# A change to a kernel

A Trainium2 kernel in raw Bass. Each change is traced through the code before it is run; then its result is given, and at the end why.

## The inputs

From the reference program:

~~~python
D_MODEL = 1024
BATCH = 1
SEQ = 1024
DEPTH = 1
DEC_BATCH = 8
DEC_SEQ = 1
PAST_LEN = 8192
PAGE_SIZE = 128
HEAD_DIM = 64
D_MIX = D_MODEL
SSD_HEADS = 8
SSD_D = SSD_HEADS * HEAD_DIM
SSD_GROUPS = 2
SSD_HEADS_PER_GROUP = SSD_HEADS // SSD_GROUPS
SSD_STATE = 128
SSD_CONV = 4
SSD_CONV_CH = SSD_D + 2 * SSD_GROUPS * SSD_STATE
SSD_CHUNK = 128
NSA_HEADS = 8
NSA_KV_HEADS = 2
NSA_GQA = NSA_HEADS // NSA_KV_HEADS
NSA_D = NSA_HEADS * HEAD_DIM
KV_D = NSA_KV_HEADS * HEAD_DIM
CMP_BLOCK = 64
CMP_HIDDEN = 128
SEL_BLOCK = 64
TOP_N = 16
WINDOW = 512
Q_BLOCK = 128
ROT_DIM = HEAD_DIM // 4
ROPE_THETA = 500000.0
N_EXPERTS = 64
TOP_K = 6
N_EXPERT_GROUPS = 8
TOPK_GROUPS = 4
D_EXPERT = 256
D_SHARED = 256
ROUTED_SCALE = 2.5
MOE_BLOCK = 128
DEEPNORM_ALPHA = (2.0 * DEPTH) ** 0.25
DEEPNORM_BETA = (8.0 * DEPTH) ** -0.25
LN_EPS = 1e-5
RMS_EPS = 1e-5
NEG = -1e30
FORCED_SCORE = 1e4
D_IN = sum(IN_SIZES)
kernel_name = 'hymba_ssd_nsa_moe_deepnorm_step'
~~~

The reference program's inputs, by name, type and shape:

~~~text
x_prompt: float32 [1, 1024, 1024]
x_sample: float32 [8, 1, 1024]
cache_kv_cmp: float32 [1, 640, 128, 2, 2, 64]
cache_kv_sel: float32 [1, 640, 128, 2, 2, 64]
page_table: int32 [8, 64]
cache_kv_win: float32 [1, 8, 512, 2, 2, 64]
state_ssm: float32 [1, 8, 8, 64, 128]
state_conv: float32 [1, 8, 3, 1024]
emb_ln_g: float32 [1024]
emb_ln_b: float32 [1024]
w_in: float32 [1, 1024, 2848]
conv_w: float32 [1, 4, 1024]
conv_b: float32 [1, 1024]
dt_bias: float32 [1, 8]
a_log: float32 [1, 8]
d_skip: float32 [1, 8]
ssd_norm_w: float32 [1, 512]
cmp_pe: float32 [1, 2, 64, 64]
cmp_w1: float32 [1, 2, 64, 64, 128]
cmp_b1: float32 [1, 2, 128]
cmp_w2: float32 [1, 2, 128, 64]
cmp_b2: float32 [1, 2, 64]
w_out: float32 [1, 1024, 1024]
ln1_g: float32 [1, 1024]
ln1_b: float32 [1, 1024]
router_w: float32 [1, 1024, 64]
router_bias: float32 [1, 64]
exp_w_gate: float32 [1, 64, 1024, 256]
exp_w_up: float32 [1, 64, 1024, 256]
exp_w_down: float32 [1, 64, 256, 1024]
sh_w_gate: float32 [1, 1024, 256]
sh_w_up: float32 [1, 1024, 256]
sh_w_down: float32 [1, 256, 1024]
ln2_g: float32 [1, 1024]
ln2_b: float32 [1, 1024]
~~~

## The kernel

This version passes the check below. Parts that the changes do not touch are left out, as marked.

~~~python
from contextlib import ExitStack
import numpy as np
import concourse.bass as bass
from concourse import mybir
F32 = mybir.dt.float32
I32 = mybir.dt.int32
U32 = mybir.dt.uint32
ALU = mybir.AluOpType
ACT = mybir.ActivationFunctionType
AX = mybir.AxisListType
P = 128
D = 1024
DC = D // P
SEQ = 1024
NT = SEQ // P
NS = 8
NTOK = SEQ + NS
# ... lines 18 to 20 left out
HD = 64
NH = 8
GQA = 4
RH = 8
KV = 256
# ... lines 26 to 28 left out
SCALE = HD ** -0.5
# ... lines 30 to 39 left out
    def sb(name, shape, dt=F32):
        t = ctx.enter_context(nc.sbuf_tensor(name, shape, dt))
        return t
    k.ident = sb("ident", [P, P])
    k.mask_le = sb("mask_le", [P, P])
    k.ones = sb("ones", [P, P])
    k.gd = sb("gd", [P, NT + 1, 32])
    return k
def project(nc, k, d):
    with ExitStack() as ctx:
        def sb(name, shape, dt=F32):
            return ctx.enter_context(nc.sbuf_tensor(name, shape, dt))
        def ps(name, shape):
            return ctx.enter_context(nc.psum_tensor(name, shape, F32))
        def sem(name):
            k.sems.append(ctx.enter_context(nc.semaphore(name)))
            return k.sems[-1]
# ... lines 57 to 68 left out
        pT = ps("pT", [P, 2, 512])
# ... lines 70 to 192 left out
        def _(g):
# ... lines 194 to 206 left out
        def _(pe):
            pe.sem_inc(hT_in_psum, 1)
            pe.sem_inc(heads_in_psum, 1)
            pe.wait_ge(consts, 16 * 9)
            def tile(t, R):
                pe.wait_ge(xn_ready, t + 1)
                pe.wait_ge(heads_out, t + 1)
                for c in range(DC):
                    last = nc.tensor.transpose(pT[:, c // 4, (c % 4) * P:(c % 4) * P + R],
                                               xn[0:R, c * P:(c + 1) * P], k.ident[0:R, 0:R])
                last.then_inc(hT_in_psum, 1)
# ... lines 218 to 249 left out
                nc.tensor.transpose(pKV[:, P:P + R], st[0:R, 1536:1664],
                                    k.ident[0:R, 0:R]).then_inc(heads_in_psum, 1)
# ... lines 252 to 258 left out
        def _(act):
            for free in (heads_out, qr_out, q_out, wg_out, xbc_out, z_out, conv_taken):
                act.sem_inc(free, 1)
            act.sem_inc(z_stored, 16)
# ... lines 263 to 265 left out
            def tile(t, R, xbc_dst, first=False):
                act.wait_ge(hT_in_psum, t + 2)
                for i in range(2):
                    last = nc.scalar.copy(hT[:, i * 4:i * 4 + 4, 0:R],
                                          pT[:, i, :].rearrange("p (c r) -> p c r", r=P)[:, :, 0:R])
                last.then_inc(hT_ready, 1)
                act.wait_ge(qr_out, t + 2)
                nc.scalar.copy(st[0:R, 0:512], pQ[0:R, :]).then_inc(q_out, 1)
# ... lines 274 to 276 left out
                nc.scalar.copy(xbc_dst, pX[:, :, :].rearrange("p b (c r) -> p (b c) r", r=P)[:, :, 0:R]
                               ).then_inc(xbc_out, 1)
# ... lines 279 to 285 stand in the diff
                act.wait_ge(z_stored, t * 16 + 16)
                nc.scalar.activation(zst[0:R, :], pZ[0:R, :], ACT.Silu).then_inc(z_out, 1)
            tile(0, P, k.xbcT[:, :, 3:3 + P], first=True)
# ... lines 289 to 292 left out
    def sb(name, shape, dt=F32):
        return ctx.enter_context(nc.sbuf_tensor(name, shape, dt))
    k.qT, k.qrT = sb("qT", [P, 4, NTOK]), sb("qrT", [P, 4, NTOK])
# ... lines 296 to 299 left out
    def sb(name, shape, dt=F32):
        return ctx.enter_context(nc.sbuf_tensor(name, shape, dt))
# ... lines 302 to 309 left out
def ssd(nc, k, d):
    with ExitStack() as ctx:
        def sb(name, shape, dt=F32):
            return ctx.enter_context(nc.sbuf_tensor(name, shape, dt))
        def ps(name, shape):
            return ctx.enter_context(nc.psum_tensor(name, shape, F32))
        def sem(name):
            k.sems.append(ctx.enter_context(nc.semaphore(name)))
            return k.sems[-1]
# ... lines 319 to 338 left out
        hx, ys = sb("hx", [P, 4, P]), sb("ys", [P, 4, NS])
# ... lines 340 to 342 left out
        pX, pB, pS, pY1, pY2 = (ps(n, [P, 512]) for n in ("ssd_pX", "ssd_pB", "ssd_pS", "ssd_pY1", "ssd_pY2"))
# ... lines 344 to 346 left out
        staged, in_psum, d_ready, exp_ready, m_ready = sem("staged"), sem("chunk_in_psum"), sem("d_ready"), sem("exp_ready"), sem("m_ready")
# ... lines 348 to 354 left out
        def _(sp):
# ... lines 356 to 373 left out
            sp.dma_start(zt[0:NS], d["z_silu"][SEQ:NTOK]).then_inc(z_loaded, 16)
# ... lines 375 to 396 left out
            def stage(c, u):
                nc.gpsimd.tensor_copy(prs_[u][:], pr[:, bass.ds(c, 1)].rearrange("p a k h -> p (a k) h"))
                nc.gpsimd.tensor_copy(cs_[u][:], cv[:, :, bass.ds(c * P, P)])
                g.drain().then_inc(staged, 1)
# ... lines 401 to 665 left out
GP = 32
# ... lines 667 to 671 left out
def compress(nc, k, d):
    with ExitStack() as ctx:
        def sb(name, shape, dt=F32):
            return ctx.enter_context(nc.sbuf_tensor(name, shape, dt))
        def ps(name, shape):
            return ctx.enter_context(nc.psum_tensor(name, shape, F32))
        def sem(name):
            k.sems.append(ctx.enter_context(nc.semaphore(name)))
            return k.sems[-1]
# ... lines 681 to 735 left out
            def step(b, h, x, n, last):
                sp.wait_ge(pages_used[x], n + 1)
                load_pages(sp, b, h, x, SP_PAGES, pages_loaded)
            groups(sp, step)
        @block.gpsimd
        def _(g):
            g.wait_ge(pt_loaded, 16)
            def step(b, h, x, n, last):
                g.wait_ge(pages_used[x], n + 1)
                load_pages(g, b, h, x, POOL_PAGES, pool_pages_loaded)
# ... lines 746 to 753 left out
        def _(pe):
# ... lines 755 to 765 left out
            def layer2(b):
                pe.wait_ge(kv_copied, b + 1)
                for h in range(2):
                    pe.wait_ge(hid_ready[h], b + 2)
                    at = h * GP * 2
# ... lines 771 to 777 left out
            def step(b, h, x, n, last):
                pe.wait_ge(pages_loaded[x], n * direct + direct + (PROMPT_DMAS if x == PX else 0))
                pe.wait_ge(pool_pages_loaded[x], n * pool + pool)
                pe.wait_ge(hid_ready[h], b + 1)
                layer1(x, h, lambda c, kv: cached[x][:, c, kv], 4 * GP)
                if h == 0 and not (isinstance(b, int) and b == 0):
                    layer2(b - 1)
# ... lines 785 to 787 left out
        def _(act):
            act.sem_inc(hid_ready[0], 1)
            for x in range(NB - 1):
                act.sem_inc(pages_used[x], 1)
# ... lines 792 to 804 left out
            def step(b, h, x, n, last):
                act.wait_ge(pages_used[x], n + 2)
                act.wait_ge(kv_in_psum, b + 1)
                silu(h, GP)
                with (act.If(last) if last is not None else ExitStack()):
                    load_pages(act, b + 1 + h, 1 - h, x, ACT_PAGES, pages_loaded)
            groups(act, step)
        @block.vector
        def _(v):
# ... lines 814 to 832 left out
def attend(nc, k, d):
    with ExitStack() as ctx:
        def sb(name, shape, dt=F32):
            return ctx.enter_context(nc.sbuf_tensor(name, shape, dt))
        def ps(name, shape):
            return ctx.enter_context(nc.psum_tensor(name, shape, F32))
        def sem(name):
            k.sems.append(ctx.enter_context(nc.semaphore(name)))
            return k.sems[-1]
        V = [sb(f"v_rows{br}", [P, NT, P]) for br in range(2)]
        K = [k.kselT, k.kwinT]
        diag, oldest = sb("mask_diag", [P, P]), sb("mask_oldest", [P, P])
# ... lines 845 to 851 stand in the diff
        nm, L, r = sb("neg_max", [P, 4]), sb("row_sum", [P, 4]), sb("gate_over_sum", [P, 4])
        Pc, PcT = sb("cmp_probs", [P, NT, P]), sb("cmp_probsT", [P, NT, P])
        mc, lc = sb("cmp_max", [P, NT, 8]), sb("cmp_sum", [P, NT, 8])
        pS = [ps(f"att_pS{u}", [P, 2, 512]) for u in range(2)]
        pT = ps("att_pT", [P, 2, 512])
        pO = [ps(f"att_pO{u}", [P, 512]) for u in range(2)]
# ... lines 858 to 868 stand in the diff
        NC_ = 8
        def branch(j):
            return j // 2, j % 2
        def first_key(t, br):
# ... lines 873 to 894 stand in the diff
                             (spread, "spread16"), (slot, "slot_mask")):
# ... lines 896 to 900 left out
            sp.dma_start(d["x1"][NTOK:NTOK + P], zeros[:]).then_inc(filled, 16)
            sp.dma_start(d["acc"][NTOK:NTOK + P], zeros[:]).then_inc(filled, 16)
            for t in range(NT):
                sp.wait_ge(o_used, 16 * (t + 1) + 2)
                sp.dma_start(d["mix"][t * P:(t + 1) * P, 512:D], y[:, t]).then_inc(y_stored, 16)
            sp.wait_ge(y_stored, 16 * NT)
# ... lines 907 to 967 stand in the diff
                pe.wait_ge(pt_copied, c * 4 + (t * 16 + j + 1))
                for i in range(keys(t, br) // P):
                    mm = nc.tensor.transpose(pT[:, i // 4, (i % 4) * P:(i % 4 + 1) * P], Pr[j % 2][:, i * P:(i + 1) * P],
                                             k.ident[:])
                mm.then_inc(t_done, 1)
            def values(t, c, j):
                br, gr = branch(j)
                k0, n = first_key(t, br) // P, keys(t, br) // P
                unit = c * 4 + (t * 16 + j)
                pe.wait_ge(pt_copied, unit + 2)
                pe.wait_ge(o_used, unit + 1)
                for i in range(n):
                    mm = nc.tensor.matmul(pO[j % 2][:, 0:P], PT[j % 2][:, i], V[br][:, k0 + i], start=(i == 0), stop=(i == n - 1))
                mm.then_inc(pv_done, 1)
# ... lines 982 to 992 left out
            for t in range(NT):
                if t >= 2:
# ... lines 995 to 1002 stand in the diff
            v.memset(kbd[:], 0.0)
# ... lines 1004 to 1012 left out
            def softmax_max(t, c, j):
# ... lines 1014 to 1020 stand in the diff
                v.drain()
                nc.vector.tensor_reduce(nm[:, j:j + 1], S[:, 0:n], AX.X, ALU.max, negate=True).then_inc(max_ready, 1)
            def add_out(t, c, j):
                br, gr = branch(j)
# ... lines 1025 to 1031 stand in the diff
            v.wait_ge(c_scores, 1)
            hs = Pc[:].rearrange("p t (h j) -> p t h j", j=16)
# ... lines 1034 to 1053 left out
            nc.vector.tensor_copy(PcT[:], pT[:].rearrange("p a (b q) -> p (a b) q", q=P))
            v.drain().then_inc(c_turned_sb, 1)
            for t in range(NT):
# ... lines 1057 to 1064 stand in the diff
            act.sem_inc(exp_free, 2)
            def exp(t, c, j):
                br, gr = branch(j)
                n = keys(t, br)
                act.wait_ge(max_ready, c * 4 + (t * 16 + j + 1))
                nc.scalar.activation(Pr[j % 2][:, 0:n], pS[j % 2][:].rearrange("p a b -> p (a b)")[:, 0:n], ACT.Exp,
                                     bias=nm[:, j:j + 1], accum_out=L[:, j:j + 1])
                act.drain().then_inc(exp_done, 1)
                act.sem_inc(exp_free, 1)
            def turned(t, c, j):
                br, gr = branch(j)
                unit = c * 4 + (t * 16 + j)
                n = keys(t, br) // P
                act.wait_ge(t_done, unit + 1)
                act.wait_ge(pv_done, unit + 1)
                nc.scalar.copy(PT[j % 2][:].rearrange("p a b -> p (a b)")[:, 0:n * P],
# ... lines 1081 to 1088 stand in the diff
def sample(nc, k, d):
    with ExitStack() as ctx:
        def sb(name, shape, dt=F32):
            return ctx.enter_context(nc.sbuf_tensor(name, shape, dt))
        def ps(name, shape):
            return ctx.enter_context(nc.psum_tensor(name, shape, F32))
        def sem(name):
            k.sems.append(ctx.enter_context(nc.semaphore(name)))
            return k.sems[-1]
# ... lines 1098 to 1108 left out
        W = QR + 1
        tile = [sb(f"kv_piece{u}", [P, W, 2, 2, HD]) for u in range(2)]
        prod = sb("prod", [P, 4 * W * HD])
        S, m, M = sb("piece_S", [P, 2, 4, W]), sb("piece_m", [P, 2, 4]), sb("piece_M", [P, 2, 4])
# ... lines 1113 to 1115 left out
        lj, Mj, wj = sb("l_joined", [32, 2, 2]), sb("M_joined", [32, 2, 2]), sb("w_joined", [32, 2, 2])
# ... lines 1117 to 1124 left out
        local_max, max_turned, max_joined, max_spread, p_ready, pv_done = (
            sem(n) for n in ("local_max", "max_turned", "max_joined", "max_spread", "p_ready", "pv_done"))
        last_head, prod_used = sem("last_head_multiplied"), sem("prod_used")
        idx_ready, shifted, expd, new_rows, stored, y_ready = (
            sem(n) for n in ("idx_ready", "shifted", "expd", "new_rows", "smp_stored", "y8_ready"))
# ... lines 1130 to 1132 left out
        def _(sp):
# ... lines 1134 to 1138 left out
            sp.dma_start(d["kv_win_sample"][:, 511, :], d["kv_win_all"][SEQ:NTOK]).then_inc(stored, 16)
# ... lines 1140 to 1152 left out
            sp.dma_start(d["mix"][SEQ:NTOK, 512:D], y.rearrange("p a b c -> p (a b c)")).then_inc(stored, 16)
            sp.wait_ge(stored, 48)
        @block.gpsimd
        def _(g):
            def gather(n):
                u = (n + 1) % 2
                if n:
                    g.wait_ge(pv_done, n)
                g.indirect_dma_start(tile[u][:, 0:QR].rearrange("p r a h e -> p (r a h e)"), None, d["cache_kv_sel"],
                                     bass.IndirectOffsetOnAxis(idx[:, n:n + 1], 0)).then_inc(gathered[u], 16)
# ... lines 1163 to 1181 left out
        def _(pe):
# ... lines 1183 to 1192 left out
            nc.tensor.transpose(pC[0:64, 0:P], sA[:], k.ident[:]).then_inc(pe_, 1)
# ... lines 1194 to 1197 left out
            nc.tensor.transpose(pC[:, 2 * P:2 * P + 64], sP[:], k.ident[0:64, 0:64]).then_inc(pe_, 1)
# ... lines 1199 to 1203 left out
            for b in range(NS):
                for gr in range(2):
                    at = b * 8 + gr * 4
# ... lines 1207 to 1212 left out
            for n, sel in enumerate(PIECES):
                hs, u, rows = (2, 0, QR + 1) if sel is None else (1, n % 2, QR)
                pe.wait_ge(local_max, n + 1)
                nc.tensor.transpose(pM[0:4 * hs, 0:P], m[:, 0:hs].rearrange("p h c -> p (h c)"), k.ident[:]).then_inc(max_turned, 1)
                pe.wait_ge(max_joined, n + 1)
                nc.tensor.transpose(pM[:, P:P + 4 * hs], mtx[0:4 * hs].rearrange("p a b -> p (a b)"),
                                    k.ident[0:4 * hs, 0:4 * hs]).then_inc(max_spread, 1)
# ... lines 1220 to 1228 left out
                mm.then_inc(pv_done, 1)
            pe.wait_ge(dve, 6)
            for c in range(4):
                for gr in range(2):
                    at = (c * 2 + gr) * HD
# ... lines 1234 to 1237 left out
        def _(act):
            act.wait_ge(shifted, 1)
            nc.scalar.activation(sP[:], sP[:], ACT.Exp, scale=SCALE, accum_out=st1[:, 1:2])
            act.drain().then_inc(expd, 1)
# ... lines 1242 to 1250 stand in the diff
            v.wait_ge(pe_, 1)
# ... lines 1252 to 1269 left out
            v.wait_ge(expd, 1)
# ... lines 1271 to 1314 left out
            def piece(n, u, heads, rows):
                hs = len(heads)
# ... lines 1317 to 1365 left out
            v.wait_ge(pv_done, len(PIECES))
# ... lines 1367 to 1376 left out
            v.wait_ge(expd, len(PIECES) + 2)
# ... lines 1378 to 1404 left out
NE, TOPK, NGRP, KGRP = 64, 6, 8, 4
NBLK = (NTOK * TOPK + NE * (P - 1)) // P + 1
MIN_BLK = NTOK * TOPK // P
FE = 256
def alloc_routing(nc, ctx, k):
    def sb(name, shape, dt=F32):
        return ctx.enter_context(nc.sbuf_tensor(name, shape, dt))
    k.toks = sb("slot_token", [P, P], I32)
    k.slot_w = sb("slot_weight", [P, NBLK])
    k.plan = sb("block_plan", [1, P], I32)
def route(nc, k, d):
    with ExitStack() as ctx:
        def sb(name, shape, dt=F32):
            return ctx.enter_context(nc.sbuf_tensor(name, shape, dt))
        def ps(name, shape):
            return ctx.enter_context(nc.psum_tensor(name, shape, F32))
        def sem(name):
            k.sems.append(ctx.enter_context(nc.semaphore(name)))
            return k.sems[-1]
# ... lines 1424 to 1428 left out
        acc = sb("acc_tile", [P, D])
        mT, xT = sb("mixT", [P, DC, P]), sb("x1T", [P, DC, P])
        hs, eg, hT = sb("sh_h", [P, FE]), sb("sh_e", [P, FE]), sb("sh_hT", [P, 2, P])
        stats, mv, rstd = sb("stats1", [P, 2, 6]), sb("mv1", [P, 2]), sb("rstd1", [P, 2])
        mhalf, eps = sb("mhalf1", [P, 1]), sb("eps1", [P, 1])
        sc_, bi = sb("scores", [P, NE]), sb("biased", [P, NE])
# ... lines 1435 to 1438 left out
        oh, ohw = sb("choice_oh", [P, TOPK, NE]), sb("choice_prod", [P, TOPK, NE])
        ws = sb("w_sum", [P, 2])
# ... lines 1441 to 1455 stand in the diff
        pR, pH = pRH[:, 0:P], pRH[:, P:3 * P]
        consts, mix_loaded, xr_loaded, mix_in_psum, mixT_ready, proj_done, in_used = (
            sem(n) for n in ("r_consts", "mix_loaded", "xr_loaded", "mix_in_psum", "mixT_ready", "proj_done", "in_used"))
        stats_ready, rstd_ready, x1_ready, x1_in_psum, x1T_ready, router_done, gu_done = (
# ... lines 1460 to 1470 stand in the diff
            step(-1, -1, 1, P, P, None)
            with eng.Fori(0, NT // 2 - 1) as i:
                for u in range(2):
                    step(i * 2 + u, i, u, P, P, P)
            step(NT - 2, NT // 2 - 1, 0, NS, P, P)
            step(NT - 1, NT // 2 - 1, 1, None, NS, P)
            step(NT, NT // 2, 0, None, None, NS)
        @block.sync
        def _(sp):
            def step(t, i, u, Rm, Rx, Rh):
                if Rm:
                    sp.wait_ge(mix_in_psum, t + 3)
                    sp.dma_start(mx[0:Rm], d["mix"][bass.ds(t * P + 2 * P, Rm)]).then_inc(mix_loaded, 16)
                    sp.wait_ge(in_used, t + 3)
                    sp.dma_start(xr[0:Rm], d["xres"][bass.ds(t * P + 2 * P, Rm)]).then_inc(xr_loaded, 16)
                if Rx:
                    sp.wait_ge(x1_ready, t + 2)
                    sp.dma_start(d["x1"][bass.ds(t * P + P, Rx)], xs[1 - u][0:Rx]).then_inc(x1_stored[1 - u], 16)
                if Rh:
                    sp.wait_ge(acc_ready, t + 2)
                    sp.dma_start(d["acc"][bass.ds(t * P, Rh)], acc[0:Rh]).then_inc(acc_stored, 16)
            step(-2, -1, 0, P, None, None)
            for dst_, src in ((gain, bcast(d["ln1_g"], [P, D])), (bias, bcast(d["ln1_b"], [P, D])),
# ... lines 1494 to 1496 left out
                              (sd, d["sh_down"].rearrange("(c p) n -> p c n", p=P)), (io64, d["iota"][:, 0:NE]), (io128, d["iota"]),
# ... lines 1498 to 1503 stand in the diff
        @block.gpsimd
        def _(g):
# ... lines 1506 to 1512 left out
                nc.gpsimd.tensor_tensor(rstd[0:R, 1:2], rstd[0:R, 0:1], mhalf[0:R, :], ALU.pow).then_inc(rstd_ready, 1)
# ... lines 1514 to 1519 stand in the diff
            pe.wait_ge(k.w_out_loaded, 16)
            def turn(src, R, done):
                for c in range(DC):
                    mm = nc.tensor.transpose(pT[:, c // 4, (c % 4) * P:(c % 4) * P + R], src[0:R, c * P:(c + 1) * P],
                                             k.ident[0:R, 0:R])
                mm.then_inc(done, 1)
            def step(t, i, u, Rm, Rx, Rh):
# ... lines 1527 to 1565 left out
            pe.wait_ge(dv, 1)
            m2 = mask[:].rearrange("p t e -> p (t e)")
            for i, (a, b) in enumerate(((0, 512), (512, (NT + 1) * NE))):
                nc.tensor.matmul(pT[:, i, 0:b - a], lt[:], m2[:, a:b], start=True, stop=True)
                mm = nc.tensor.matmul(pO[:, i, 0:b - a], k.ones[:], m2[:, a:b], start=True, stop=True)
# ... lines 1571 to 1583 stand in the diff
                for n in range(2):
                    nc.scalar.copy(dst[:, n * 4:n * 4 + 4, 0:R], pT[:, n, :].rearrange("p (c r) -> p c r", r=P)[:, :, 0:R])
                act.drain().then_inc(done, 1)
            def step(t, i, u, Rm, Rx, Rh):
                if Rm:
                    act.wait_ge(mix_in_psum, t + 4)
                    turned(mT, Rm, mixT_ready)
                if Rh:
                    act.wait_ge(h_in_psum, t + 1)
                    nc.scalar.copy(hT[:, :, 0:Rh], pH.rearrange("p (c r) -> p c r", r=P)[:, :, 0:Rh]).then_inc(hT_ready, 1)
                if Rx:
                    act.wait_ge(x1_in_psum, t + 2)
                    turned(xT, Rx, x1T_ready)
                    act.wait_ge(gu_done, t + 2)
                    nc.scalar.activation(eg[0:Rx], pG[0:Rx, 0:FE], ACT.Exp, scale=-1.0).then_inc(exp_ready, 1)
                    act.wait_ge(router_done, t + 2)
                    act.wait_ge(r_free, t + 2)
                    nc.scalar.activation(sc_[0:Rx], pR[0:Rx, 0:NE], ACT.Exp, scale=-1.0).then_inc(scores_ready, 1)
            pipeline(act, step)
        @block.vector
        def _(v):
            v.sem_inc(in_used, 1)
            v.sem_inc(acc_ready, 1)
            v.sem_inc(r_free, 1)
            v.sem_inc(x1_stored[0], 16)
            v.sem_inc(x1_stored[1], 16)
# ... lines 1610 to 1619 stand in the diff
            def norm(t, half, xs, stored, R):
                v.wait_ge(proj_done, t + 1)
# ... lines 1622 to 1648 left out
            def choose(t, R):
# ... lines 1650 to 1687 left out
                nc.vector.tensor_tensor(oh[0:R], i3, e3(ef[0:R, bass.ds(t, 1)].rearrange("p a c -> p c a"), [R, TOPK, NE]),
                                        ALU.is_equal)
                v.drain()
                nc.vector.tensor_reduce(mask[0:R, bass.ds(t, 1)].rearrange("p a e -> p (a e)"),
# ... lines 1692 to 1698 stand in the diff
                v.drain()
# ... lines 1700 to 1709 left out
            def step(t, i, u, Rm, Rx, Rh):
                if Rh:
                    add_shared(t, xs[u], Rh)
                if Rm:
                    norm(t + 2, i + 1, xs[u], x1_stored[u], Rm)
                if Rx:
                    hidden(t + 1, Rx)
                    choose(t + 1, Rx)
            pipeline(v, step)
            v.drain().then_inc(dv, 1)
            v.wait_ge(pp, 1)
# ... lines 1721 to 1748 left out
            v.drain().then_inc(dv, 1)
            nc.vector.tensor_tensor(dst[:], dst[:], e3(nbl[:].rearrange("p (a e) -> p a e", a=1), [P, NT + 1, NE]), ALU.add)
            v.drain()
            for t in range(NT + 1):
                nc.vector.tensor_tensor(oh[:], e3(io64[:].rearrange("p (a e) -> p a e", a=1), [P, TOPK, NE]),
                                        e3(ef[:, t].rearrange("p (c a) -> p c a", a=1), [P, TOPK, NE]), ALU.is_equal)
                v.drain()
                nc.vector.tensor_tensor(oh[:], oh[:], e3(dst[:, t].rearrange("p (a e) -> p a e", a=1), [P, TOPK, NE]), ALU.mult)
# ... lines 1757 to 1779 stand in the diff
            nc.vector.tensor_scalar(half_counts[:, 0:NBLK // 2], io64[0:1, 0:NBLK // 2], 2.0, incl[0:1, NE - 1:NE], ALU.mult, ALU.is_lt)
            v.drain()
            nc.vector.tensor_reduce(ws[0:1, 0:1], half_counts[:, 0:NBLK // 2], AX.X, ALU.add)
            v.drain()
# ... lines 1784 to 1797 stand in the diff
            return ctx.enter_context(nc.sbuf_tensor(name, shape, dt))
        def ps(name, shape):
            return ctx.enter_context(nc.psum_tensor(name, shape, F32))
        def sem(name):
            k.sems.append(ctx.enter_context(nc.semaphore(name)))
            return k.sems[-1]
# ... lines 1804 to 1809 left out
        pT = ps("e_pT", [P, 2, 512])
        pG, pY = two(ps, "e_pG", [P, 512]), two(ps, "e_pY", [P, 2, 512])
# ... lines 1812 to 1821 left out
        def _(sp):
# ... lines 1823 to 1839 left out
        def _(g):
# ... lines 1841 to 1846 left out
            def add(n, u, first=False):
                if not first:
                    g.wait_ge(y_added, n * 16)
                    g.sem_inc(ysb_free, 1)
# ... lines 1851 to 1877 left out
        def _(pe):
            pe.sem_inc(x_turned, 2)
            pe.sem_inc(gu_done, 2)
            pe.sem_inc(down_done, 2)
            nb = number_of_blocks(pe)
            def turn(n, i, u):
                pe.wait_ge(gathered[u], i * 16 + 16)
                x8 = xg[u][:].rearrange("s (p c) -> s c p", c=DC)
                for c in range(DC):
                    mm = nc.tensor.transpose(pT[:, c // 4, (c % 4) * P:(c % 4 + 1) * P], x8[:, c], k.ident[:])
                mm.then_inc(x_turned, 1)
# ... lines 1889 to 1961 left out
def finish(nc, k, d):
    with ExitStack() as ctx:
        def sb(name, shape, dt=F32):
            return ctx.enter_context(nc.sbuf_tensor(name, shape, dt))
        def sem(name):
            k.sems.append(ctx.enter_context(nc.semaphore(name)))
            return k.sems[-1]
        gain, bias = sb("ln2_g_sb", [P, D]), sb("ln2_b_sb", [P, D])
        acc, out = sb("f_acc", [P, NT + 1, D]), sb("f_out", [P, NT + 1, D])
# ... lines 1971 to 1976 left out
        rows = [P] * NT + [NS]
# ... lines 1978 to 2009 left out
        def _(act):
# ... lines 2011 to 2015 left out
        def _(v):
# ... lines 2017 to 2088 left out
FORMS = {
    "y_prompt": (SEQ, D), "y_sample": (NS, D), "kv_cmp_prompt": (SEQ, KV), "kv_sel_prompt": (SEQ, KV),
    "kv_win_prompt": (512, KV), "ssm_prompt": (NH * HD, P), "conv_prompt": (3, D), "kv_cmp_sample": (NS, KV),
    "kv_sel_sample": (NS, KV), "kv_win_sample": (NS, 512, KV), "ssm_sample": (NS, NH * HD, P),
    "conv_sample": (NS, 3, D),
# ... lines 2094 to 2100 stand in the diff
    inv = (500000.0 ** (-np.arange(RH, dtype=np.float32) / RH)).astype(np.float32)
    pos = np.concatenate([np.arange(SEQ), np.full(P, PAST)]).astype(np.float32)
    ang = pos[:, None] * inv[None]
# ... lines 2104 to 2112 left out
def laid_out(a):
    cols = np.cumsum([0, 512, 1024, 8, 512, 128, 128, 128, 128, 128, 128, 24])
    z, xbc, dt, q, kc, vc, ks, vs, kw, vw, g = (np.arange(cols[n], cols[n + 1]) for n in range(11))
    pair = np.array([g_ * GQA + c for c in range(GQA) for g_ in range(2)])
# ... lines 2117 to 2145 left out
        for step in steps[6:]:
# ... lines 2147 to 2167 left out
~~~

## The check

Each version is built for the chip and then run in the instruction-level simulator with its race detector on. The run must end, and the outputs must be finite and agree with the reference within bounds. A version can fail by a data race, a semaphore race, a deadlock, NaN or inf, wrong values, a read of memory that it has not written, or a refusal by the build. The simulator fills memory that was never written with NaN and refuses most reads of bytes that still belong to an earlier tile.

## Change 1, to the kernel above

~~~diff
--- before.py
+++ after.py
@@ -279,7 +279,7 @@
                 act.wait_ge(heads_in_psum, t + 2)
                 at = bass.ds(t * P, R)
                 nc.scalar.copy(k.qT[:, :, at], pT[:, 0, :].rearrange("p (c r) -> p c r", r=P)[:, :, 0:R])
-                nc.scalar.copy(k.qrT[:, :, at], pT[:, 1, :].rearrange("p (c r) -> p c r", r=P)[:, :, 0:R])
+                nc.scalar.activation(k.qrT[:, :, at], pT[:, 1, :].rearrange("p (c r) -> p c r", r=P)[:, :, 0:R], ACT.Copy, scale=SCALE)
                 nc.scalar.copy(k.kselT[:, at], pKV[:, 0:R])
                 nc.scalar.copy(k.kwinT[:, at], pKV[:, P:P + R]).then_inc(heads_out, 1)
                 act.wait_ge(z_done, t + 1)
@@ -845,7 +845,6 @@
         visn, vis = sb("cmp_mask", [P, NT, 16]), sb("cmp_vis", [P, NT, 16])
         spread, slot = sb("spread16", [16, P]), sb("slot_mask", [P, 8])
         kbd, vbd = sb("kc_blockdiag", [P, 32]), sb("vc_blockdiag", [P, 512])
-        qst = [sb(f"q_staged{g}", [P, P]) for g in range(2)]
         Pr = [sb(f"probs{u}", [P, SEQ]) for u in range(2)]
         PT = [sb(f"probsT{u}", [P, NT, P]) for u in range(2)]
         y = sb("nsa_y", [P, NT, 512])
@@ -858,11 +857,11 @@
         consts = sem("att_consts")
         c_scores, c_shift, c_exp, c_probs, c_turned, c_turned_sb, c_out, y_start = (
             sem(n) for n in ("c_scores", "c_shift", "c_exp", "c_probs", "c_turned", "c_turned_sb", "c_out", "y_start"))
-        staged, s_done, max_ready, exp_done, t_done, pt_copied, pv_done, o_used = (
-            sem(n) for n in ("q_is_staged", "s_done", "max_ready", "exp_done", "t_done", "pt_copied", "pv_done", "o_used"))
+        s_done, max_ready, exp_done, t_done, pt_copied, pv_done, o_used = (
+            sem(n) for n in ("s_done", "max_ready", "exp_done", "t_done", "pt_copied", "pv_done", "o_used"))
         y_stored, y_free = sem("nsa_y_stored"), sem("vbd_ready")
         exp_free, ratio_ready = sem("exp_free"), sem("ratio_ready")
-        scale, minus_one, inv = sb("q_scale", [P, P]), sb("minus_one", [P, 1]), sb("inv_sum", [P, 4])
+        minus_one, inv = sb("minus_one", [P, 1]), sb("inv_sum", [P, 4])
         zeros_ready, filled = sem("zeros_ready"), sem("slots_filled")
         zeros = sb("zero_rows", [P, D])
         block = ctx.enter_context(nc.Block())
@@ -873,22 +872,7 @@
             return 0 if br == 0 else max(0, t - WIN_T) * P
         def keys(t, br):
             return (t + 1) * P - first_key(t, br)
-        def pipeline(eng, t, stages):
-            depth = len(stages) - 1
-            def step(c, j, first):
-                for i, stage in enumerate(stages):
-                    if stage is None or (first and j - i < 0):
-                        continue
-                    stage(t, c if j - i >= 0 else c - 1, (j - i) % 4)
-            for j in range(4):
-                step(0, j, True)
-            with eng.Fori(1, 4) as c:
-                for j in range(4):
-                    step(c, j, False)
-            for j in range(depth):
-                for i in range(j + 1, depth + 1):
-                    if stages[i] is not None:
-                        stages[i](t, 3, 4 + j - i)
+        units = [(t, c, j) for t in range(NT) for c in range(4) for j in range(4)]
         @block.sync
         def _(sp):
             for dst, src in ((diag, "mask_diag"), (oldest, "mask_neg"), (visn, "cmp_mask"), (vis, "cmp_vis"),
@@ -907,61 +891,38 @@
             sp.wait_ge(filled, 32)
         @block.gpsimd
         def _(g):
-            g.memset(qst[0][:], 0.0)
-            g.memset(qst[1][:], 0.0)
             g.memset(zeros[:], 0.0)
-            g.memset(scale[:], SCALE)
             g.memset(minus_one[:], -1.0)
             g.drain().then_inc(zeros_ready, 1)
-            def stage(t, c):
-                g.wait_ge(s_done, c * 4 + (t * 16 + 4))
-                g.nop()
-                for gr in range(2):
-                    rows = slice(gr * 64, gr * 64 + 64)
-                    nc.gpsimd.tensor_tensor(qst[gr][rows, :],
-                                            k.qrT[rows, bass.ds(c, 1), t * P:(t + 1) * P].rearrange("p a n -> p (a n)"),
-                                            scale[rows, :], ALU.mult)
-                g.drain().then_inc(staged, 1)
             def ratio(t, c, j):
                 br, gr = branch(j)
                 g.wait_ge(exp_done, c * 4 + (t * 16 + j + 1))
                 g.nop()
                 nc.gpsimd.tensor_tensor(inv[:, j:j + 1], L[:, j:j + 1], minus_one[:], ALU.pow)
                 g.drain()
-                nc.gpsimd.tensor_tensor(r[:, j:j + 1], k.gd[:, t, bass.ds(c * 2 + ((br + 1) * 8 + gr), 1)], inv[:, j:j + 1],
+                nc.gpsimd.tensor_tensor(r[:, j:j + 1], k.gd[:, t, c * 2 + (br + 1) * 8 + gr:c * 2 + (br + 1) * 8 + gr + 1], inv[:, j:j + 1],
                                         ALU.mult)
                 g.drain().then_inc(ratio_ready, 1)
-            def pair(t, c, before):
-                stage(t, c)
-                if before is not None:
-                    ratio(*before, 3)
-                for j in range(3):
-                    ratio(t, c, j)
-            for t in range(NT):
-                pair(t, 0, (t - 1, 3) if t else None)
-                with g.Fori(1, 4) as c:
-                    pair(t, c, (t, c - 1))
-            ratio(NT - 1, 3, 3)
+            for unit in units:
+                ratio(*unit)
         @block.tensor
         def _(pe):
-            pe.sem_inc(s_done, 4)
             pe.sem_inc(pv_done, 2)
             pe.wait_ge(consts, 16 * NC_)
             nc.tensor.matmul(pT[:, 0, 0:P], spread[:], k.vc_p[:].rearrange("p h e -> p (h e)"), start=True,
                              stop=True).then_inc(c_turned, 1)
             def scores(t, c, j):
-                br, gr = branch(j)
+                br, _ = branch(j)
                 k0, n = first_key(t, br), keys(t, br)
+                pe.wait_ge(exp_free, c * 4 + (t * 16 + j + 2))
                 for i in range(0, n, 512):
                     w = min(512, n - i)
-                    mm = nc.tensor.matmul(pS[j % 2][:, i // 512, 0:w], qst[gr][:], K[br][:, k0 + i:k0 + i + w],
-                                          start=True, stop=True)
-                mm.then_inc(s_done, 1)
-            def scores_staged(t, c, j):
-                if j == 0:
-                    pe.wait_ge(staged, c + (t * 4 + 1))
-                pe.wait_ge(exp_free, c * 4 + (t * 16 + j + 1))
-                scores(t, c, j)
+                    for gr in range(2):
+                        rows = slice(gr * 64, gr * 64 + 64)
+                        mm = nc.tensor.matmul(pS[gr][:, i // 512, 0:w],
+                                              k.qrT[rows, c, t * P:(t + 1) * P], K[br][rows, k0 + i:k0 + i + w], start=True, stop=True)
+                        if i + w == n:
+                            mm.then_inc(s_done, 1)
             def turn(t, c, j):
                 br, gr = branch(j)
                 pe.wait_ge(exp_done, c * 4 + (t * 16 + j + 1))
@@ -995,8 +956,16 @@
                     pe.wait_ge(y_start, t - 1)
                 nc.tensor.matmul(pO[t % 2][:], PcT[:, t], vbd[:], start=True, stop=True).then_inc(c_out, 1)
             pe.wait_ge(y_start, NT)
-            for t in range(NT):
-                pipeline(pe, t, (scores_staged, turn, values))
+            for n, (t, c, j) in enumerate(units):
+                if j % 2 == 0:
+                    scores(t, c, j)
+                if n >= 1:
+                    turn(*units[n - 1])
+                if n >= 2:
+                    values(*units[n - 2])
+            turn(*units[-1])
+            values(*units[-2])
+            values(*units[-1])
         @block.vector
         def _(v):
             v.sem_inc(o_used, 2)
@@ -1014,7 +983,7 @@
                 br, gr = branch(j)
                 n = keys(t, br)
                 S = pS[j % 2][:].rearrange("p a b -> p (a b)")
-                v.wait_ge(s_done, c * 4 + (t * 16 + j + 5))
+                v.wait_ge(s_done, c * 4 + (t * 16 + j + 1))
                 nc.vector.tensor_tensor(S[:, n - P:n], S[:, n - P:n], diag[:], ALU.add)
                 if br == 1 and t >= WIN_T:
                     nc.vector.tensor_tensor(S[:, 0:P], S[:, 0:P], oldest[:], ALU.add)
@@ -1025,7 +994,7 @@
                 unit = c * 4 + (t * 16 + j)
                 v.wait_ge(pv_done, unit + 3)
                 v.wait_ge(ratio_ready, unit + 1)
-                ys = y[:, t, bass.ds(c * P + gr * HD, HD)]
+                ys = y[:, t, c * P + gr * HD:c * P + (gr + 1) * HD]
                 nc.vector.scalar_tensor_tensor(out=ys, in0=pO[j % 2][:, gr * HD:gr * HD + HD], scalar=r[:, j:j + 1], in1=ys,
                                                op0=ALU.mult, op1=ALU.add)
                 v.drain().then_inc(o_used, 1)
@@ -1057,8 +1026,12 @@
                 v.wait_ge(c_out, t + 1)
                 nc.vector.tensor_copy(y[:, t], pO[t % 2][:])
                 v.drain().then_inc(y_start, 1)
-            for t in range(NT):
-                pipeline(v, t, (softmax_max, None, None, add_out))
+            for n, unit in enumerate(units):
+                softmax_max(*unit)
+                if n >= 3:
+                    add_out(*units[n - 3])
+            for unit in units[-3:]:
+                add_out(*unit)
         @block.scalar
         def _(act):
             act.sem_inc(pt_copied, 1)
@@ -1081,8 +1054,11 @@
                                pT[:].rearrange("p a b -> p (a b)")[:, 0:n * P]).then_inc(pt_copied, 1)
             act.wait_ge(c_shift, 1)
             nc.scalar.activation(Pc[:], Pc[:], ACT.Exp, scale=SCALE).then_inc(c_exp, 1)
-            for t in range(NT):
-                pipeline(act, t, (exp, turned))
+            for n, unit in enumerate(units):
+                exp(*unit)
+                if n >= 1:
+                    turned(*units[n - 1])
+            turned(*units[-1])
 NJ = 16
 QR = 32
 PIECES = [None, (0, 0), (0, 1), (1, 0), (1, 1)]
@@ -1242,9 +1218,9 @@
             for n, sel in enumerate(PIECES):
                 act.wait_ge(shifted, n + 2)
                 hs, rows = (2, QR + 1) if sel is None else (1, QR)
-                nc.scalar.activation(S[:, 0:hs, :, 0:rows], S[:, 0:hs, :, 0:rows], ACT.Exp, scale=SCALE).then_inc(expd, 1)
+                nc.scalar.activation(S[:, 0:hs, :, 0:rows], S[:, 0:hs, :, 0:rows], ACT.Exp).then_inc(expd, 1)
             act.wait_ge(shifted, len(PIECES) + 2)
-            nc.scalar.activation(wj[:], wj[:], ACT.Exp, scale=SCALE).then_inc(expd, 1)
+            nc.scalar.activation(wj[:], wj[:], ACT.Exp).then_inc(expd, 1)
         @block.vector
         def _(v):
             v.wait_ge(consts, 16 * (NC_ - 1))
@@ -1441,15 +1417,13 @@
         mask, pre, dst = sb("chosen", [P, NT + 1, NE]), sb("tokens_before", [P, NT + 1, NE]), sb("dest_all", [P, NT + 1, NE])
         cmp_, nbl, incl = sb("cnt_cmp", [P, NE, 16]), sb("n_blocks_e", [P, NE]), sb("blocks_incl", [P, NE])
         dstf = sb("dest_f", [P, NT + 1, TOPK])
-        chosen_w = sb("choice_weight", [P, NT + 1, TOPK])
-        blkf, slotf = sb("dest_block", [P, NT + 1, TOPK]), sb("dest_in_block", [P, NT + 1, TOPK])
+        dest = sb("dest_slot", [P, NT + 1, TOPK], I32)
+        choice = sb("token_and_weight", [P, NT + 1, TOPK, 2])
         tokf = sb("tok_f", [P, NT + 1])
-        in_block = [sb(f"block_oh{u}", [P, TOPK, 2, NBLK]) for u in range(2)]
-        at_slot = [sb(f"slot_oh{u}", [P, TOPK, P]) for u in range(2)]
-        vacant = sb("vacant", [P, NBLK])
         ip, ble, be = sb("iota_p", [P, 1]), sb("blk_cmp", [P, NE]), sb("blk_expert", [P, 1])
         half_counts = sb("half_counts", [1, NE])
         io128 = sb("slot_in_block", [P, P])
+        empty, slots = sb("empty_slots", [NBLK, P, 2]), sb("slot_rows", [NBLK, P, 2])
         pT = ps("r_pT", [P, 2, 512])
         pO, pD = ps("r_pO", [P, 2, 512]), ps("r_pD", [P, 2, 512])
         pRH, pG = ps("r_pRH", [P, 512]), ps("r_pG", [P, 512])
@@ -1460,11 +1434,11 @@
             sem(n) for n in ("r_stats", "r_rstd", "x1_ready", "x1_in_psum", "x1T_ready", "router_done", "gu_done"))
         exp_ready, h_ready, h_in_psum, hT_ready, down_done, acc_ready, acc_stored, r_free = (
             sem(n) for n in ("r_exp", "sh_h_ready", "sh_h_in_psum", "sh_hT_ready", "sh_down_done", "acc_ready", "acc_stored", "router_read"))
-        dv, pp, choices_ready, placed = (sem(n) for n in ("d_steps", "p_steps", "choice_onehots", "placed"))
+        dv, pp, zero_stored, dest_ready, scattered, slots_loaded = (
+            sem(n) for n in ("d_steps", "p_steps", "zero_stored", "dest_ready", "scattered", "slots_loaded"))
         scores_ready = sem("scores_ready")
         x1_stored = [sem(f"x1_stored{u}") for u in range(2)]
         block = ctx.enter_context(nc.Block())
-        rows_of = [P] * NT + [NS]
         def pipeline(eng, step, begun=False):
             if not begun:
                 step(-2, -1, 0, P, None, None)
@@ -1498,6 +1472,13 @@
                               (lt, d["mask_lt"]), (thr, d["block_starts"]), (tokf, d["token_ids"]), (ip, d["iota_p"])):
                 sp.dma_start(dst_[:] if not isinstance(dst_, bass.AP) else dst_, src).then_inc(consts, 16)
             pipeline(sp, step, begun=True)
+            sp.wait_ge(dv, 1)
+            sp.dma_start(d["slot_rows"].rearrange("(n s) a -> n (s a)", s=P), empty[:].rearrange("n s a -> n (s a)")
+                         ).then_inc(zero_stored, 16)
+            sp.wait_ge(scattered, 16 * TOPK * (NT + 1))
+            sp.wait_ge(zero_stored, 16)
+            sp.dma_start(slots[:].rearrange("n s a -> n (s a)"), d["slot_rows"].rearrange("(n s) a -> n (s a)", s=P)
+                         ).then_inc(slots_loaded, 16)
             sp.wait_ge(x1_stored[0], 16 * (NT // 2 + 2))
             sp.wait_ge(x1_stored[1], 16 * (NT // 2 + 1))
             sp.wait_ge(acc_stored, 16 * (NT + 2))
@@ -1514,6 +1495,13 @@
             with g.Fori(0, NT) as t:
                 inv_std(t, P)
             inv_std(NT, NS)
+            g.wait_ge(zero_stored, 16)
+            for t in range(NT + 1):
+                g.wait_ge(dest_ready, t + 1)
+                R = P if t < NT else NS
+                for c in range(TOPK):
+                    g.indirect_dma_start(d["slot_rows"], bass.IndirectOffsetOnAxis(dest[0:R, t, c:c + 1], 0),
+                                         choice[0:R, t, c], None).then_inc(scattered, 16)
         @block.tensor
         def _(pe):
             pe.sem_inc(mix_in_psum, 1)
@@ -1571,13 +1559,10 @@
             mm.then_inc(pp, 1)
             pe.wait_ge(dv, 2)
             nc.tensor.transpose(pR[0:1], be[:], k.ident[:]).then_inc(pp, 1)
-            for t, R in enumerate(rows_of):
-                pe.wait_ge(choices_ready, t + 1)
-                for c in range(TOPK):
-                    mm = nc.tensor.matmul(pG[:, 0:2 * NBLK], at_slot[t % 2][0:R, c],
-                                          in_block[t % 2][0:R, c].rearrange("p a n -> p (a n)"),
-                                          start=(t == 0 and c == 0), stop=(t == NT and c == TOPK - 1))
-                mm.then_inc(placed, 1)
+            pe.wait_ge(slots_loaded, 16)
+            for a in range(2):
+                mm = nc.tensor.transpose(pG[:, a * P:a * P + NBLK], slots[:, :, a], k.ident[0:NBLK, 0:NBLK])
+            mm.then_inc(pp, 1)
         @block.scalar
         def _(act):
             def turned(dst, R, done):
@@ -1610,10 +1595,13 @@
             v.sem_inc(acc_stored, 16)
             v.memset(mask[:], 0.0)
             v.memset(ef[:], 0.0)
-            v.memset(chosen_w[:], 0.0)
+            v.memset(choice[:], 0.0)
+            v.memset(empty[:], 0.0)
             v.wait_ge(consts, 16 * 13)
             v.drain()
-            nc.vector.tensor_scalar(tokf[:], tokf[:], 1.0, None, ALU.add)
+            nc.vector.tensor_scalar(empty[:, :, 0], io128[0:NBLK], float(NTOK), None, ALU.add)
+            for c in range(TOPK):
+                nc.vector.tensor_copy(choice[:, :, c, 0], tokf[:])
             v.drain()
             def e3(ap, shape):
                 return bcast(ap, shape)
@@ -1692,7 +1680,7 @@
                                         oh[0:R].rearrange("p c e -> p e c"), AX.X, ALU.add)
                 nc.vector.tensor_tensor(ohw[0:R], oh[0:R], e3(sc_[0:R].rearrange("p (a e) -> p a e", a=1), [R, TOPK, NE]), ALU.mult)
                 v.drain().then_inc(r_free, 1)
-                wt = chosen_w[0:R, bass.ds(t, 1)].rearrange("p a c -> p (a c)")
+                wt = choice[0:R, bass.ds(t, 1), :, 1].rearrange("p a c -> p (a c)")
                 nc.vector.tensor_reduce(wt, ohw[0:R], AX.X, ALU.add)
                 v.drain()
                 nc.vector.tensor_reduce(ws[0:R, 0:1], wt, AX.X, ALU.add)
@@ -1757,23 +1745,7 @@
                 v.drain()
                 nc.vector.tensor_reduce(dstf[:, t], oh[:], AX.X, ALU.add)
                 v.drain()
-            nc.vector.tensor_scalar(blkf[:], dstf[:], 1.0 / P, (P - 1) / (2.0 * P), ALU.mult, ALU.subtract)
-            v.drain()
-            nc.vector.tensor_scalar(blkf[:], blkf[:], 12582912.0, None, ALU.add)
-            v.drain()
-            nc.vector.tensor_scalar(blkf[:], blkf[:], 12582912.0, None, ALU.subtract)
-            v.drain()
-            nc.vector.scalar_tensor_tensor(out=slotf[:], in0=blkf[:], scalar=-float(P), in1=dstf[:], op0=ALU.mult, op1=ALU.add)
-            v.drain()
-            for t, R in enumerate(rows_of):
-                if t >= 2:
-                    v.wait_ge(placed, t - 1)
-                for c in range(TOPK):
-                    nc.vector.tensor_scalar(at_slot[t % 2][0:R, c], io128[0:R], slotf[0:R, t, c:c + 1], None, ALU.is_equal)
-                    for a, value in enumerate((tokf[0:R, t:t + 1], chosen_w[0:R, t, c:c + 1])):
-                        last = nc.vector.tensor_scalar(in_block[t % 2][0:R, c, a], io128[0:R, 0:NBLK], blkf[0:R, t, c:c + 1],
-                                                       value, ALU.is_equal, ALU.mult)
-                last.then_inc(choices_ready, 1)
+                nc.vector.tensor_copy(dest[:, t], dstf[:, t]).then_inc(dest_ready, 1)
             v.wait_ge(pp, 2)
             nc.vector.tensor_copy(k.plan[:, 0:NBLK], pR[0:1, 0:NBLK])
             nc.vector.tensor_copy(k.plan[:, P - 1:P], incl[0:1, NE - 1:NE])
@@ -1784,14 +1756,9 @@
             nc.vector.tensor_tensor(ws[0:1, 1:2], incl[0:1, NE - 1:NE], ws[0:1, 0:1], ALU.subtract)
             v.drain()
             nc.vector.tensor_copy(k.plan[:, P - 3:P - 1], ws[0:1, 0:2])
-            v.wait_ge(placed, NT + 1)
-            nc.vector.tensor_copy(k.slot_w[:], pG[:, NBLK:2 * NBLK])
-            nc.vector.tensor_scalar(vacant[:], pG[:, 0:NBLK], 0.0, None, ALU.is_equal)
-            nc.vector.tensor_scalar(ip[:], ip[:], float(NTOK + 1), None, ALU.add)
-            v.drain()
-            nc.vector.tensor_scalar(vacant[:], vacant[:], ip[:, 0:1], -1.0, ALU.mult, ALU.add)
-            v.drain()
-            nc.vector.tensor_tensor(k.toks[:, 0:NBLK], vacant[:], pG[:, 0:NBLK], ALU.add)
+            v.wait_ge(pp, 3)
+            nc.vector.tensor_copy(k.toks[:, 0:NBLK], pG[:, 0:NBLK])
+            nc.vector.tensor_copy(k.slot_w[:], pG[:, P:P + NBLK])
 def experts(nc, k, d):
     with ExitStack() as ctx:
         def sb(name, shape, dt=F32):
@@ -2094,7 +2061,7 @@
 }
 SCRATCH = {
     "xres": (NTOK, D), "z_silu": (NTOK, 512), "kv_win_all": (NTOK, KV), "mix": (NTOK, D), "x1": (NTOK + P, D),
-    "acc": (NTOK + P, D),
+    "acc": (NTOK + P, D), "slot_rows": (NBLK * P, 2),
 }
 def constants():
     i = np.arange(P)
~~~

### Trace

**Step 1. Hunks.**
- `project`: `k.qrT` is written by a ScalarE `Copy` with `scale=SCALE`.
- `attend` tiles: `qst`, `scale` and semaphore `staged` go. `pipeline` is replaced by the list `units` (128 entries).
- `attend` GpSimd: `stage` goes and `ratio` runs over `units`.
- `attend` PE: `scores` handles a pair (both `gr`) from 64-row slices of `qrT` and `K`, into `pS[0]` and `pS[1]`. Initial `s_done` 4 goes and the `exp_free` wait becomes unit+2.
- `attend` VectorE and ScalarE: flat loops; `s_done` wait is unit+1.
- `sample`: two `Exp` lose `scale=SCALE`.
- `route`: one-hot placement goes. `dest`, `choice`, `empty`, `slots`, DRAM `slot_rows` and semaphores `zero_stored`, `dest_ready`, `scattered`, `slots_loaded` come in.

**Step 2. Scaling.** The old prompt path multiplied `qrT` by SCALE while staging, and its `Exp` had no scale; the new one scales on writing `qrT`, which gives the same scores. `tile` also serves the eight sample rows, so `sample` receives scaled rotated queries. `S` and `wj` hold score differences, now already scaled, and both `Exp` calls dropped the factor. `sP` and the prompt's `Pc` keep `scale=SCALE`; they are the compressed branch, whose query is the unscaled `qT`. The sample lines that multiply the queries are left out, so this rests on the names. A PSUM source and fp32 SBUF destination are legal for ScalarE.

**Step 3. Are the 64-row matmuls right?** `pair` puts head c of group 0 before head c of group 1, so `qrT[rows, c]` holds group `gr` in `gr*64..`. `K[br][rows]` starts on the same partition. The old zero-padded `qst` contributed nothing on the other 64 rows. The output is [128, w], w up to 512, one bank. For j=2, `branch` gives br=1 for both j=2 and j=3, with `gr` equal to j%2, so `pS[gr]` is the bank pair that `pS[j % 2]` later reads. For t=7, br=0, n=1024: i=0 and i=512, each with two groups in separate tensors. The Trainium skill's PSUM page says different row tiles must not write one bank at once; here rows 0–63 only meet `pS[0]` and rows 64–127 only `pS[1]`. All 8 banks (4+2+2) are as before.

**Step 4. `s_done`.** Each pair increments twice, only when `i + w == n`. Unit 0 waits 1, unit 1 waits 2, unit 126 waits 127, unit 127 waits 128: total 128. For n=1024 the first increment follows both group 0 chunks in program order, and matmuls complete in order. The removed initial 4 matches the fall from +5 to +1; `stage`, the other waiter, is gone.

**Step 5. Can a pair overwrite scores in use?** `exp_free` starts at 2. Unit 0 waits 2. Unit 2 waits 4, hence exps 0 and 1. Unit 64 waits 66, exps 0..63. Unit 126 waits 128, exps 0..125. Both `pS` tensors are thus released, and `softmax_max` precedes its exp through `max_ready`. One point is different from before: formerly `turn(n-2)` and its `exp_done` wait also covered the release, whereas exp n-1 is now covered only by `act.sem_inc(exp_free, 1)`. The skill's PSUM page warns that a sequencer increment does not wait for engine work, but says a drain waits until the engine is idle. `act.drain()` stands between the exp and the increment. If a drain holds the sequencer, the order is complete; this stays the thinnest edge in `attend`.

**Step 6. Deadlock by hand.**
- PE: scores(0); turn(0); scores(2), turn(1), values(0); turn(2), values(1); scores(4), turn(3), values(2).
- ScalarE: exp0, exp1, turned0, exp2, turned1, exp3, turned2.

scores(2) needs exp1, which needs max1 and `s_done` 2, both from scores(0). turned0 needs turn(0), issued before scores(2). turn(1) needs `pt_copied` for turned0. VectorE: max0..max3, add_out0, max4. max2 and max3 need scores(2). add_out0 needs `pv_done` 3, from values(0), which needs turned0. scores(4) needs exp3, which needs max3, ahead of add_out0. The steady state repeats this; at the tail PE issues turn(127), values(126), values(127) and ScalarE ends with turned(127). No cycle.

**Step 7. Reused small buffers.** exp(n) rewrites `Pr[n%2]` after turned(n-2) waited on `t_done`. turned(n) waits `pv_done` n+1, so values n-2 has left `PT`. values(n) waits `o_used` n+1, so add_out(n-2) has left `pO`. For `L[:, j]`: exp(4) needs max(4), issued after add_out(0), which waited `ratio_ready` 1. `r[:, j]` is rewritten by ratio(4) only after exp 4, hence after the drained add_out(0). `nm[:, 1]` is rewritten by max(5), whose scores wait exps 0..3. The output DMA waits `16*(t+1)+2`, the initial 2 plus sixteen units per tile; still correct.

**Step 8. Route: buffer contents.** NBLK = 14320//128 + 1 = 112. `empty[:, :, 0]` is slot + 1032 and its weight is 0; the old expression also left NTOK + slot in vacant places. `tokf` no longer gains 1, matching the lost -1. `choice` is zeroed, drained, then token ids are copied; weights go to component 1. The `wt` view has strides 12 (size 1) and 2 (size 6), and 6·2 = 12, so the grouping is legal. `dest` is an int32 cast of an exact small integer; the old code's floor and remainder show that `dstf` was a zero-based global slot. New SBUF use is smaller than the removed one-hots.

**Step 9. Route: order.** SP waits `dv` 1, after a vector drain that follows `empty` and the weights, and stores `empty`. GpSimd waits `zero_stored` 16 before any scatter, so initial rows have landed. `dest_ready` t+1 comes from the copy into `dest[:, t]`, itself after a drain. The scatter is issued from GpSimd, as indirect DMA needs, with [R,1] indices and [R,2] data. SP waits 16·6·9 = 864, exactly 54 DMAs, before loading `slots`. The DMA page warns about repeated destinations: a slot is a distinct rank within an expert, so no row repeats within or across DMAs. Whether the detector takes a scatter's footprint by real rows or as the whole tensor is not printed; with real rows the 54 unordered scatters are disjoint.

**Step 10. Route: tail.** PE waits `slots_loaded`, then transposes [112,128] into `pG[:, 0:112]` and `pG[:, 128:240]`, identity 112×112. `pG`'s last shared-expert reader finished before `dv` 1. `pp` becomes 3, and VectorE waits 3 before copying tokens and weights. `k.toks` is int32 and `k.slot_w` is [P,112]. Removed `placed` and `choices_ready` have no printed waiter left. `slot_rows` is declared in `SCRATCH` with 14336 rows.

**Step 11. Weighing.** No certain fault was found. The riskiest new accesses are the unordered scatters into `slot_rows`, closed by `sp.wait_ge(scattered, 16 * TOPK * (NT + 1))` and `g.wait_ge(zero_stored, 16)`, and the pair overwrite of `pS`, closed by the `exp_free` wait behind `act.drain()`. The remaining doubt is a data race in either. The forecast is a pass.

Verdict before the run: it passes the check (chance of passing: 80 in 100).

### Result

The version passed the check. It also gave the right result on a Trainium2 chip.

## Why change 1 passed

A near version deadlocked:

~~~text
DeadlockException: Deadlock detected!
simulate(): machine quiescent with 8 timeline(s) still parked — deadlock:
  Core 0: ACT waits for DVE, DVE waits for PE, PE waits for ACT.
  The program has branches, so an instruction said to be still to come may never run.
  Core 0: ACT is stuck at I-10165 (Activation, kernel.py:1063): max_ready (Sem191) is 16 and must be >= 17. DVE I-9247 (TensorReduce, kernel.py:1015) would add 1, but comes 5 instructions after I-9241, where DVE is stuck; 55 more instructions would add to it.
[cut]
~~~

From that version to this one (the hunks that bear on the fault; 4 others are left out):

~~~diff
--- before.py
+++ after.py
@@ -873,20 +873,5 @@
         def keys(t, br):
             return (t + 1) * P - first_key(t, br)
-        def pipeline(eng, t, stages):
-            depth = len(stages) - 1
-            def step(c, j, first):
-                for i, stage in enumerate(stages):
-                    if stage is None or (first and j - i < 0):
-                        continue
-                    stage(t, c if j - i >= 0 else c - 1, (j - i) % 4)
-            for j in range(4):
-                step(0, j, True)
-            with eng.Fori(1, 4) as c:
-                for j in range(4):
-                    step(c, j, False)
-            for j in range(depth):
-                for i in range(j + 1, depth + 1):
-                    if stages[i] is not None:
-                        stages[i](t, 3, 4 + j - i)
+        units = [(t, c, j) for t in range(NT) for c in range(4) for j in range(4)]
         @block.sync
         def _(sp):
@@ -1051,6 +1027,10 @@
                 nc.vector.tensor_copy(y[:, t], pO[t % 2][:])
                 v.drain().then_inc(y_start, 1)
-            for t in range(NT):
-                pipeline(v, t, (softmax_max, None, None, add_out))
+            for n, unit in enumerate(units):
+                softmax_max(*unit)
+                if n >= 3:
+                    add_out(*units[n - 3])
+            for unit in units[-3:]:
+                add_out(*unit)
         @block.scalar
         def _(act):
~~~

The easiest place to break was the `attend` schedule at a tile boundary. PE issues `scores` at n=16, `turn` of unit 15 and `values` of unit 14, then `turn` of unit 16 ahead of `values` of unit 15. That `turn` waits `exp_done` 17, so it needs the exponential and the maximum of unit 16.

In the near version PE already ran so, but VectorE still used `pipeline(v, t, (softmax_max, None, None, add_out))`. Its tail runs `add_out` for units 13, 14 and 15 before the next tile's first `softmax_max`. `add_out` of unit 15 needs `pv_done` 18, which only `values` of unit 15 supplies. The cycle is DVE for PE, PE for ACT, ACT for DVE. The message agrees: ACT has `max_ready` 16 and needs 17, and the missing TensorReduce I-9247 lies behind DVE's stuck I-9241. That I-9241 belongs to `add_out` of unit 15 is likely; the message does not name it.

The passing VectorE loop issues `softmax_max(*unit)` and only then `add_out(*units[n - 3])`, so the maximum of unit 16 precedes `add_out` of unit 13. The kernel before the change was safe because PE and ScalarE also drained per tile, through `pipeline(pe, t, ...)` and `pipeline(act, t, ...)`: the copy `turned` and the product `values` of unit 15 were both issued before anything that waits on unit 16. The deciding rule, in-order issue against these waits, comes from the code and the message.

The trace in hindsight. The forecast was right. Step 6 decided it: it placed the orders of PE, ScalarE and VectorE side by side and found each wait it named met by an earlier issue. It walked only the first units and the tail, and covered the middle with "The steady state repeats this", never stepping over unit 15 to 16; the flat `units` loops make that true. Step 2 rested on names for the sample query lines. Step 10's last reader of `pG`, and the `dest_all` arithmetic behind step 9's distinct slots, stand partly in left-out lines. The pass settles, for the simulator, the scatter footprint doubt of step 9 and the `act.drain()` edge of step 5. The chip run gave the right result.

To carry over. When one engine's software pipeline is flattened across a tile boundary, step every engine over that boundary and check that no engine drains late stages of the old tile before the first stage the others need for the new one.
